# A change to a kernel

A Trainium2 kernel in raw Bass for eight cores. Each change is traced through the code before it is run; then its result is given, and at the end why.

## The inputs

From the reference program:

~~~python
D_MODEL = 1024
BATCH = 2
SEQ = 8192
DEPTH = 1
CHUNK = 64
N_LEFT_CHUNKS = 8
BAND = (N_LEFT_CHUNKS + 1) * CHUNK
MIX_WIDTH = D_MODEL
CONV_WIDTH = MIX_WIDTH // 2
ATTN_WIDTH = MIX_WIDTH - CONV_WIDTH
HEAD_DIM = 64
N_HEADS = ATTN_WIDTH // HEAD_DIM
CONV_KERNEL = 31
MAX_REL = 128
D_FF = 2816
FFN_CONV_KERNEL = 3
IN_COLS = 2 * CONV_WIDTH + 3 * ATTN_WIDTH
EPS = 1e-6
NEG_INF = -1e30
kernel_name = "chunk_causal_conformer_hybrid_block"
def setup_inputs(seed: int = 0) -> dict:
    key = jax.random.key(seed)
    ks = jax.random.split(key, 20)
    L = DEPTH
    nrm = jax.random.normal
    f32 = jnp.float32
    return {
        "x": nrm(ks[0], (BATCH, SEQ, D_MODEL), f32),
        "norm_mix_pre": 1.0 + 0.05 * nrm(ks[1], (L, D_MODEL), f32),
        "w_in": nrm(ks[2], (L, D_MODEL, IN_COLS), f32) * D_MODEL ** -0.5,
        "conv_dw_w": nrm(ks[3], (L, CONV_KERNEL, CONV_WIDTH), f32) * CONV_KERNEL ** -0.5,
        "conv_dw_b": 0.01 * nrm(ks[4], (L, CONV_WIDTH), f32),
        "conv_ln_g": 1.0 + 0.05 * nrm(ks[5], (L, CONV_WIDTH), f32),
        "conv_ln_b": 0.01 * nrm(ks[6], (L, CONV_WIDTH), f32),
        "rel_bias": 0.5 * nrm(ks[7], (L, N_HEADS, 2 * MAX_REL + 1), f32),
        "w_out": nrm(ks[8], (L, MIX_WIDTH, D_MODEL), f32) * MIX_WIDTH ** -0.5,
        "norm_mix_post": 1.0 + 0.05 * nrm(ks[9], (L, D_MODEL), f32),
        "norm_ffn_pre": 1.0 + 0.05 * nrm(ks[10], (L, D_MODEL), f32),
        "w_up": nrm(ks[11], (L, D_MODEL, 2 * D_FF), f32) * D_MODEL ** -0.5,
        "ffn_dw_w": nrm(ks[12], (L, FFN_CONV_KERNEL, 2 * D_FF), f32) * FFN_CONV_KERNEL ** -0.5,
        "ffn_dw_b": 0.01 * nrm(ks[13], (L, 2 * D_FF), f32),
        "w_down": nrm(ks[14], (L, D_FF, D_MODEL), f32) * D_FF ** -0.5,
        "norm_ffn_post": 1.0 + 0.05 * nrm(ks[15], (L, D_MODEL), f32),
    }
~~~

## The kernel

This version passes the check below. Parts that the changes do not touch are left out, as marked.

~~~python
import numpy as np
from contextlib import ExitStack
import concourse.bass as bass
import concourse.mybir as mybir
from concourse.bass_utils import run_bass_kernel_spmd
F32 = mybir.dt.float32
BF16 = mybir.dt.bfloat16
AF = mybir.ActivationFunctionType
ALU = mybir.AluOpType
D = 1024
NT = 21
NQ = 17
QC = NQ * 128
OWN = 2048
DFF = 2816
EPS = 1e-6
NB = 53200
GR = 128
FINE, FINE_END = 9216, 12288
NH = 260
NO = 257
class Sched:
    def __init__(self, nc, es):
        self.nc = nc
        self.es = es
        self.eng = {"pe": nc.tensor, "act": nc.scalar, "dve": nc.vector,
                    "pool": nc.gpsimd, "sp": nc.sync}
        self.sem = {e: es.enter_context(nc.semaphore("s_" + e)) for e in self.eng}
        self.cnt = {e: 0 for e in self.eng}
        self.known = {e: {} for e in self.eng}
        self.wr = {}
        self.rd = {}
# ... lines 33 to 35 left out
        self.cache = {}
        self.ninst = {e: 0 for e in self.eng}
    def cells(self, ap):
        if isinstance(ap, (str, tuple)):
# ... lines 40 to 48 left out
        off = (int(ap.offset) * esz) % row
        free = sorted([(s * esz, n) for s, n in dims[1:] if n > 1 and s != 0], reverse=True)
        runs = []
        def walk(o, d):
            span = sum(s * (n - 1) for s, n in d) + esz
            full = esz
            for s, n in d:
                full *= n
            if not d or full * 2 >= span or span <= 2 * GR:
                runs.append((o, o + span))
                return
            s, n = d[0]
            for i in range(n):
                walk(o + i * s, d[1:])
# ... lines 63 to 65 left out
        for a, b in runs:
            if name != "ps" and FINE <= a < b <= FINE_END:
                out.update(range(-b // 4, -a // 4))
                continue
            for c in range(a // g, (b - 1) // g + 1):
                out.add(("ps", c) if name == "ps" else c)
        out = list(out)
        self.cache[key] = out
        return out
    def _need(self, e, tok, out):
        if tok is None:
            return
        sem, name, val, peng = tok
        if peng == "pe" and e == "pe":
            return
        if self.known[e].get(name, 0) >= val:
            return
        cur = out.get(name)
        if cur is None or cur[2] < val:
            out[name] = tok
    def _emit_waits(self, e, need):
        kn = self.known[e]
        for name, tok in need.items():
            if kn.get(name, 0) >= tok[2]:
                continue
            self.eng[e].wait_ge(tok[0], tok[2])
            kn[name] = tok[2]
            for n, v in self.snap.get((name, tok[2]), {}).items():
                if kn.get(n, 0) < v:
                    kn[n] = v
    def _deps(self, e, rc, wc, extra=None):
# ... lines 97 to 99 left out
        for c in rc:
            self._need(e, self.wr.get(c), need)
            if isinstance(c, tuple) and c[0] == "ps":
                for t in self.rd.get(c, {}).values():
                    if t[3] != e:
# ... lines 105 to 110 left out
    def _record(self, tok, rc, wc):
        for c in rc:
            r = self.rd.get(c)
            if r is None:
                r = self.rd[c] = {}
            cur = r.get(tok[1])
            if cur is None or cur[2] < tok[2]:
                r[tok[1]] = tok
        for c in wc:
            self.wr[c] = tok
            self.rd[c] = {}
    def _cl(self, aps):
        out = []
        for a in aps:
            out += self.cells(a)
        return out
    def op(self, e, fn, reads=(), writes=()):
        rc, wc = self._cl(reads), self._cl(writes)
        self._deps(e, rc, wc)
        ins = fn(self.eng[e])
        self.cnt[e] += 1
        ins.then_inc(self.sem[e], 1)
        tok = (self.sem[e], "s_" + e, self.cnt[e], e)
        self.snap[(tok[1], tok[2])] = dict(self.known[e])
        self._record(tok, rc, wc)
        self.ninst[e] += 1
    def mm(self, fn, reads=(), writes=(), last=True):
        e = "pe"
        rc, wc = self._cl(reads), self._cl(writes)
        self._deps(e, rc, wc)
        ins = fn(self.eng[e])
        self.ninst[e] += 1
        tok = (self.sem[e], "s_pe", self.cnt[e] + 1, e)
        if last:
            self.cnt[e] += 1
            ins.then_inc(self.sem[e], 1)
            self.snap[(tok[1], tok[2])] = dict(self.known[e])
        self._record(tok, rc, wc)
    def dma(self, q, slot, fn, reads=(), writes=()):
        if slot not in self.dsem:
            self.dsem[slot] = [self.es.enter_context(self.nc.semaphore("d_" + slot)), 0]
        rc, wc = self._cl(reads), self._cl(writes)
        self._deps(q, rc, wc, self.dlast.get(slot))
        ins = fn(self.eng[q])
        ds = self.dsem[slot]
        ins.then_inc(ds[0], 16)
        ds[1] += 16
        tok = (ds[0], "d_" + slot, ds[1], None)
        self.dlast[slot] = tok
        self.snap[(tok[1], tok[2])] = dict(self.known[q])
        self._record(tok, rc, wc)
def cat(*lists):
    out = []
    for l in lists:
        out += list(l)
    return out
def build_program():
    nc = bass.Bass("TRN2", target_bir_lowering=False)
    dr = lambda name, shape, dt=F32, kind="ExternalInput": nc.dram_tensor(name, shape, dt, kind=kind).ap()
    xw = dr("xw", [NT * 128, D])
    flag_d = dr("flag", [128, 1])
    w_in_d = dr("w_in", [D, 2560])
    w_out_d = dr("w_out", [D, D])
    w_up_d = dr("w_up", [D, 2 * DFF])
    w_down_d = dr("w_down", [DFF, D])
    gvec_d = dr("gvec", [4, D])
    wsh_d = dr("wsh", [128, 1280])
    mexp_d = dr("mexp", [128, 128])
    smat_d = dr("smat", [128, 128])
    cvt_d = dr("cvt", [128, 40])
    fdw_d = dr("fdw", [128, 44 * 4])
    biasT_d = dr("biasT", [8, 128, 640])
    ident_d = dr("ident", [128, 128])
    out_d = dr("out", [OWN, D], F32, "ExternalOutput")
    h1s = nc.dram_tensor("h1s", [OWN, D], F32).ap()
    scr1 = nc.dram_tensor("scr1", [4, 128, 8, NH], BF16).ap()
    scr2 = nc.dram_tensor("scr2", [4, 8, 128, NO], F32).ap()
    with ExitStack() as es:
        S = Sched(nc, es)
        big = es.enter_context(nc.sbuf_tensor("big", [128, NB], F32))
        PS = es.enter_context(nc.psum_tensor("ps", [128, 8, 512], F32))
        def view(off, shape, dt):
            n = int(np.prod(shape))
            nb = n * (4 if dt == F32 else 2)
            assert off % 4 == 0 and nb % 4 == 0 and off + nb <= NB * 4, (off, nb)
            ap = big[:, off // 4:(off + nb) // 4]
            if dt != F32:
                ap = ap.bitcast(dt)
            if len(shape) == 2:
                ap = ap.rearrange("p (a b) -> p a b", a=shape[0])
            elif len(shape) == 3:
                ap = ap.rearrange("p (a b c) -> p a b c", a=shape[0], b=shape[1])
            return ap
        ident_f = view(0, [128], F32)
        ident_b = view(512, [128], BF16)
        smat = view(768, [128], BF16)
        gbA = view(1024, [1024], F32)
        gbB = view(5120, [1024], F32)
        cvt = view(9216, [40], F32)
        fdw = view(9600, [44, 4], F32)
        flag = view(10304, [1], F32)
        nh1 = view(10308, [1], F32)
        rden = view(10312, [8], F32)
        stat = view(10344, [448], F32)
        stat_i = [0]
        def newstat():
            i = stat_i[0]
            stat_i[0] += 1
            assert stat_i[0] <= 448
            return stat[:, i:i + 1]
        E = view(12288, [8, 1024], BF16)
        kT = view(28672, [4, 13 * 128], BF16)
        V1 = view(41984, [13, 8, 65], BF16)
        qT = [view(55552 + i * 4096, [4, 512], BF16) for i in range(2)]
        qh = view(63744, [4, 32], BF16)
        pT_ring = [view(64000 + i * 2048, [2, 512], BF16) for i in range(3)]
        attn_tok = view(70144, [4, 512], BF16)
        T = [view(64000 + i * 5120, [20, 16, 8], BF16) for i in range(4)]
        hin = view(84480, [4, 8, NH], BF16)
        conv_outT = view(74240, [4, OWN], BF16)
        attn_outT = view(90752, [4, OWN], BF16)
        attn_h = view(107136, [4, 32], BF16)
        conv_h = view(12264, [4, 2], BF16)
        hglu = view(108160, [4, 8, NH], BF16)
        cf = [view(108160 + i * 8320, [8, NO], F32) for i in range(4)]
        zst = [view(108160 + i * 8320, [8 * NO], F32) for i in range(4)]
        mvr = [view(142080 + i * 1152, [NO], F32) for i in range(2)]
        cb_ring = [view(144384 + i * 1152, [2, NO], BF16) for i in range(3)]
        csq_ring = [view(147840 + i * 1152, [2, NO], BF16) for i in range(3)]
        cs2 = [view(142080 + i * 4224, [8 * NO], BF16) for i in range(2)]
        etmp = [view(o, [640], F32) for o in (101120, 103680, 60032)]
        uT = {2: view(124800, [8, 512], BF16), 1: view(132992, [8, 128], BF16), 0: view(135040, [8, 512], BF16)}
        for i in range(3):
            uT[3 + i] = view(176256 + i * 8192, [8, 512], BF16)
        W_qkv = view(151680, [8, 1536], BF16)
        wsh = view(200832, [160, 8], BF16)
        mexp = view(203392, [16, 8], BF16)
        W_glu = view(12288, [8, 1024], BF16)
        xring = [view((28672, 64000)[i // 4] + i % 4 * 4096, [1024], F32) for i in range(8)]
        ubr = [view(45056 + i * 2048, [1024], BF16) for i in range(4)]
        sigr = [view(53248 + i * 2048, [512], F32) for i in range(2)]
        junk1 = view(57344, [1024], BF16)
        wst = [view(84480 + i * 4096, [1024], F32) for i in range(5)]
        W_out = view(151680, [8, 1024], BF16)
        xt4 = [view(168064 + i * 4096, [1024], F32) for i in range(3)]
        h1r4 = [view(180352 + i * 4096, [1024], F32) for i in range(4)]
        ub4 = [view((196736, 198784, 202880)[i], [1024], BF16) for i in range(3)]
        junk4 = view(200832, [1024], BF16)
        u2T = view(12288, [8, 2052], BF16)
        W_down = view(45184, [22, 1024], BF16)
        act = view(90240, [22, 1024], BF16)
        NRING, PF = 8, 6
        wring = [view(135296 + i * 2048, [8, 128], BF16) for i in range(NRING)]
        tA = [view(151680 + i * 4224, [1026], F32) for i in range(3)]
        tB = view(164352, [1024], F32)
        h1f = [view(168448 + i * 4096, [1024], F32) for i in range(2)]
        ot = [view(176640 + i * 4096, [1024], F32) for i in range(2)]
        junkF = view(184832, [1024], BF16)
        xsb = [view(186880 + i * 4224, [1026], F32) for i in range(2)]
        w_in_v = w_in_d.rearrange("(k p) c -> p k c", p=128)
        slot_of = lambda w: 12 if w == 0 else (w - 1) % 12
        psb = lambda b: PS[:, b, :]
        psb16 = lambda b: PS[:, b, :].bitcast(BF16)
        ring_i = [0]
        def nbank(n=6):
            i = ring_i[0] % n
            ring_i[0] += 1
            return i
        def rstd_from(ssq, out, n_feat, m=128):
            tmp = newstat()
            S.op("pool", lambda e: e.tensor_scalar(out=tmp[0:m, :], in0=ssq[0:m, :], scalar1=1.0 / n_feat, scalar2=EPS, op0=ALU.mult, op1=ALU.add),
                 [ssq], [tmp])
            S.op("pool", lambda e: e.tensor_tensor(out=out[0:m, :], in0=tmp[0:m, :], in1=nh1[0:m, :], op=ALU.pow), [tmp, nh1], [out])
        order = [5, 6, 7, 8, 4] + list(range(9, 21)) + [0, 1, 2, 3]
        pos = {w: i for i, w in enumerate(order)}
        grp_of = lambda w: 0 if w < 4 else (1 if w == 4 else 2 + (w - 5) // 4)
        g0_of = {0: 0, 1: 4, 2: 5, 3: 9, 4: 13, 5: 17}
        def x_dma(w, after=()):
            i = pos[w] % 8
            S.dma("sp", "xt%d" % i, lambda e: e.dma_start(out=xring[i], in_=xw[w * 128:(w + 1) * 128, :]), after, [xring[i]])
        def s1a(w):
            xt, ub = xring[pos[w] % 8], ubr[pos[w] % 4]
            ssq, r = newstat(), newstat()
            S.op("act", lambda e: e.activation(out=junk1, in_=xt, func=AF.Square, accum_out=ssq), [xt], [junk1, ssq])
            rstd_from(ssq, r, D)
            S.op("dve", lambda e: e.scalar_tensor_tensor(out=ub, in0=xt, scalar=r, in1=gbA, op0=ALU.mult, op1=ALU.mult),
                 [xt, r, gbA], [ub])
        def s1b(w):
            ub = ubr[pos[w] % 4]
            pt = psb16(6 + pos[w] % 2)
            for k in range(8):
                S.mm(lambda e, k=k: e.transpose(out=pt[:, k * 128:(k + 1) * 128], in_=ub[:, k * 128:(k + 1) * 128], identity=ident_b),
                     [ub[:, k * 128:(k + 1) * 128], ident_b], [pt], last=(k == 7))
        def s1c(w):
            pt = psb16(6 + pos[w] % 2)
            g = grp_of(w)
            j = w - g0_of[g]
            dst = uT[g][:, :, j * 128:(j + 1) * 128]
            S.op("act", lambda e: e.copy(out=dst, in_=pt.rearrange("p (k t) -> p k t", k=8)), [pt], [dst])
        S.op("pool", lambda e: e.memset(nh1, -0.5), [], [nh1])
        def wg_dma(k):
            S.dma("sp", "wg%d" % (k % 5), lambda e: e.dma_start(out=wst[k % 5], in_=w_in_v[:, k, 0:1024]), [], [wst[k % 5]])
        def wg_cast(k):
            S.op("dve", lambda e: e.tensor_copy(out=W_glu[:, k, :], in_=wst[k % 5]), [wst[k % 5]], [W_glu[:, k, :]])
        x_dma(order[0])
        S.dma("sp", "c_g0", lambda e: e.dma_start(out=gbA, in_=gvec_d[0:1, :].partition_broadcast(128)), [], [gbA])
        for w in order[1:4]:
            x_dma(w)
        S.dma("act", "c_id", lambda e: e.dma_start(out=ident_f, in_=ident_d), [], [ident_f])
        warm = newstat()
        S.op("act", lambda e: e.activation(out=warm, in_=nh1, func=AF.Square), [nh1], [warm])
        for k in range(5):
            wg_dma(k)
        S.op("dve", lambda e: e.tensor_copy(out=ident_b, in_=ident_f), [ident_f], [ident_b])
        for w in order[:4]:
            s1a(w)
        for w in order[:4]:
            s1b(w)
            s1c(w)
        for k in range(8):
            if k == 7:
                s1a(order[4])
            wg_cast(k)
            if k < 3:
                wg_dma(5 + k)
            if 1 <= k < 5:
                x_dma(order[3 + k])
        s1a(order[5])
        S.dma("act", "c_flag", lambda e: e.dma_start(out=flag, in_=flag_d), [], [flag])
        S.dma("act", "c_cvt", lambda e: e.dma_start(out=cvt, in_=cvt_d), [], [cvt])
        S.dma("act", "c_fdw", lambda e: e.dma_start(out=fdw, in_=fdw_d.rearrange("p (a b) -> p a b", a=44)), [], [fdw])
        for w in order[8:12]:
            x_dma(w)
        nxt = [12, 6, 6, 0]
        def adv_dma():
            if nxt[0] < len(order):
                x_dma(order[nxt[0]])
                nxt[0] += 1
        def adv_a():
            if nxt[1] < len(order):
                s1a(order[nxt[1]])
                nxt[1] += 1
        def hookfn(lim):
            def f():
                if nxt[2] < lim:
                    w = order[nxt[2]]
                    nxt[2] += 1
                    s1b(w)
                    s1c(w)
                    adv_a()
                    adv_dma()
                    if nxt[3] < 8:
                        k = nxt[3]
                        nxt[3] += 1
                        S.dma("pool", "wq%d" % k, lambda e: e.dma_start(out=W_qkv[:, k, :], in_=w_in_v[:, k, 1024:2560]), [], [W_qkv[:, k, :]])
            return f
        def glu(g, hook, first=False):
            lo = 96 if g == 1 else 0
            N = 32 if g == 1 else 512
            n0 = 0 if g == 1 else 4 + 64 * (g - 2)
            nn = N // 8
            rhs = lambda k: uT[g][:, k, lo:lo + N]
            def fin(c, bg, bv):
                sg = sigr[c % 2][:, :N]
                S.op("act", lambda e: e.activation(out=sg, in_=psb(bg)[:, :N], func=AF.Sigmoid), [psb(bg)], [sg])
                dst = hglu[:, c, :, n0:n0 + nn]
                S.op("dve", lambda e: e.tensor_tensor(out=dst, in0=psb(bv)[:, :N].rearrange("p (n s) -> p s n", s=8),
                                                      in1=sg.rearrange("p (n s) -> p s n", s=8), op=ALU.mult), [psb(bv), sg], [dst])
            def blk(col, b, ks):
                for k in ks:
                    S.mm(lambda e, k=k: e.matmul(psb(b)[:, :N], lhsT=W_glu[:, k, col:col + 128], rhs=rhs(k), start=(k == 0), stop=(k == 7)),
                         [W_glu[:, k, col:col + 128], rhs(k)], [psb(b)], last=(k == 7))
            cols = [((4 + c) * 128, c * 128) for c in range(4)]
            if first:
                banks = [nbank() for _ in range(6)]
                for k in range(8):
                    for j in range(6):
                        blk(cols[j // 2][j % 2], banks[j], [k])
                for w in order[4:6]:
                    s1b(w)
                for c in range(3):
                    fin(c, banks[2 * c], banks[2 * c + 1])
                for w in order[4:6]:
                    s1c(w)
                    adv_a()
                    adv_dma()
                cs_ = [3]
            else:
                cs_ = [0, 1, 2, 3]
            for c in cs_:
                bg, bv = nbank(), nbank()
                blk(cols[c][0], bg, range(8))
                if g != 1:
                    hook()
                blk(cols[c][1], bv, range(8))
                fin(c, bg, bv)
                if c % 2 == 0 or g == 1:
                    hook()
                if g == 5:
                    S.dma("sp", "hst%d" % c, lambda e, c=c: e.dma_start(out=scr1[c], in_=hglu[:, c, :, :]), [hglu[:, c, :, :]], [("scr1", c)])
                    S.dma("sp", "hld%d" % c, lambda e, c=c: e.dma_start(
                        out=hin[:, c, :, :], in_=scr1[c].rearrange("(b c) s n -> (c s) b n", c=16)), [("scr1", c)], [hin[:, c, :, :]])
        def build_T(cc):
            dst = T[cc % 4]
            S.op("dve", lambda e: e.tensor_tensor(out=dst, in0=wsh[:, cc * 20:(cc + 1) * 20, :].unsqueeze(2).to_broadcast([128, 20, 16, 8]),
                                                  in1=mexp.unsqueeze(1).to_broadcast([128, 20, 16, 8]), op=ALU.mult), [wsh, mexp], [dst])
        glu(2, hookfn(9), first=True)
        S.dma("pool", "c_wsh", lambda e: e.dma_start(out=wsh, in_=wsh_d.rearrange("p (a b) -> p a b", b=8)), [], [wsh])
        S.dma("pool", "c_mexp", lambda e: e.dma_start(out=mexp, in_=mexp_d.rearrange("p (a b) -> p a b", b=8)), [], [mexp])
        S.dma("pool", "c_smat", lambda e: e.dma_start(out=smat, in_=smat_d), [], [smat])
        glu(1, hookfn(9))
        while nxt[2] < 9:
            hookfn(9)()
        glu(3, hookfn(13))
        while nxt[2] < 13:
            hookfn(13)()
        glu(4, hookfn(17))
        while nxt[2] < 17:
            hookfn(17)()
        for h in range(3):
            S.dma("sp", "et%d" % h, lambda e, h=h: e.dma_start(out=etmp[h], in_=biasT_d[h]), [], [etmp[h]])
        glu(5, hookfn(21))
        while nxt[2] < 21:
            hookfn(21)()
        S.op("pool", lambda e: e.memset(V1[:, :, :, 64:65], 1.0), [], [V1])
        for a, b in ((0, 4), (12, 13)):
            S.op("pool", lambda e, a=a, b=b: e.tensor_scalar(out=V1[:, a:b, :, 64:65], in0=V1[:, a:b, :, 64:65], scalar1=flag, scalar2=1e-30,
                                                             op0=ALU.mult, op1=ALU.max), [V1[:, a:b, :, 64:65], flag], [V1[:, a:b, :, 64:65]])
        def build_E(h):
            et = etmp[h % 3]
            S.op("act", lambda e: e.activation(out=E[:, h, 0:640], in_=et, func=AF.Exp), [et], [E[:, h, 0:640]])
            if h + 3 < 8:
                S.dma("sp", "et%d" % (h % 3), lambda e: e.dma_start(out=et, in_=biasT_d[h + 3]), [], [et])
        def copy_E(h):
            S.op("dve", lambda e: e.tensor_copy(out=E[:, h, 640:1024], in_=E[:, h, 0:384]), [E[:, h, 0:384]], [E[:, h, 640:1024]])
        flip = [0, "alt", False]
        pend = []
        tick = [0]
        gen_i = [0]
        def evac(dst, src, eng=None):
            if eng is None:
                eng = ("dve", "act")[flip[0] % 2] if flip[1] == "alt" else flip[1]
                flip[0] += 1
            def go():
                if eng == "act":
                    S.op("act", lambda e: e.copy(out=dst, in_=src), [src], [dst])
                else:
                    S.op("dve", lambda e: e.tensor_copy(out=dst, in_=src), [src], [dst])
            if flip[2]:
                pend.append((4 + gen_i[0] % 2, go, tick[0]))
            else:
                go()
        def flush(age=0):
            while pend and pend[0][2] <= tick[0] - age:
                pend.pop(0)[1]()
        def proj(g, lo, N, col, bank):
            b = bank()
            for k in range(8):
                S.mm(lambda e, k=k: e.matmul(psb(b)[:, :N], lhsT=W_qkv[:, k, col:col + 128], rhs=uT[g][:, k, lo:lo + N], start=(k == 0), stop=(k == 7)),
                     [W_qkv[:, k, col:col + 128], uT[g][:, k, lo:lo + N]], [psb(b)], last=(k == 7))
            return b
        def qkv(g, bank, eng=None):
            nt = 1 if g == 1 else 4
            N = nt * 128
            w0 = g0_of[g]
            for c in range(4):
                b = proj(g, 0, N, 512 + c * 128, bank)
                if g == 0:
                    evac(kT[:, c, 12 * 128:13 * 128], psb(b)[:, 0:128], eng)
                    evac(kT[:, c, 0:384], psb(b)[:, 128:512], eng)
                else:
                    s = slot_of(w0) * 128
                    evac(kT[:, c, s:s + N], psb(b)[:, :N], eng)
                yield
            if g >= 1:
                for c in range(4):
                    if g == 1:
                        b = proj(g, 96, 32, c * 128, bank)
                        evac(qh[:, c, :], psb(b)[:, :32], eng)
                    else:
                        b = proj(g, 0, 512, c * 128, bank)
                        evac(qT[g % 2][:, c, :], psb(b)[:, :], eng)
                    yield
            if g == 4:
                S.op("pool", lambda e: e.memset(V1[:, 0:4, :, 64:65], 1.0), [], [V1[:, 0:4, :, 64:65]])
            for j in range(nt):
                b = bank()
                for k in range(8):
                    S.mm(lambda e, k=k: e.matmul(psb(b), lhsT=uT[g][:, k, j * 128:(j + 1) * 128], rhs=W_qkv[:, k, 1024:1536], start=(k == 0), stop=(k == 7)),
                         [W_qkv[:, k, 1024:1536], uT[g][:, k, j * 128:(j + 1) * 128]], [psb(b)], last=(k == 7))
                evac(V1[:, slot_of(w0 + j), :, 0:64], psb(b).rearrange("p (h d) -> p h d", h=8), eng)
                yield
        QL = 32
# ... lines 504 to 506 left out
        def halo_score(hp):
            px = pT_h[hp % 2]
            for hh in range(2):
                b = nbank()
                p0 = hh * 64
                for j in range(5):
                    kk = slot_of(4 - j) * 128
                    S.mm(lambda e, b=b, p0=p0, j=j, kk=kk: e.matmul(
                        psb(b)[:, j * QL:(j + 1) * QL], lhsT=kT[p0:p0 + 64, hp, kk:kk + 128], rhs=qh[p0:p0 + 64, hp, :],
                        start=(j == 0), stop=(j == 4), skip_group_check=True),
                         [kT[:, hp, kk:kk + 128], qh[:, hp, :]], [psb(b)], last=(j == 4))
                pxh = px[:, hh * 5 * QL:(hh + 1) * 5 * QL]
                S.op("act", lambda e, b=b, pxh=pxh: e.activation(out=pxh, in_=psb(b)[:, 0:5 * QL], func=AF.Exp, scale=0.125), [psb(b)], [px])
# ... lines 520 to 522 left out
        def halo_av(hp):
            b = nbank()
            px = pT_h[hp % 2]
            for hh in range(2):
                h = 2 * hp + hh
                for j in range(5):
                    S.mm(lambda e, hh=hh, h=h, j=j, b=b: e.matmul(
                        psb(b)[0:QL, hh * 65:hh * 65 + 65], lhsT=px[:, (hh * 5 + j) * QL:(hh * 5 + j + 1) * QL], rhs=V1[:, slot_of(4 - j), h, :],
                        start=(hh == 0 and j == 0), stop=(hh == 1 and j == 4), skip_group_check=True),
                         [px, V1[:, slot_of(4 - j), h, :]], [psb(b)], last=(j == 4 and hh == 1))
            ov = psb(b)[0:QL, 0:130].rearrange("p (h d) -> p h d", h=2)
            rd = rdh[0:QL, :]
            S.op("dve", lambda e: e.reciprocal(out=rd.unsqueeze(2), in_=ov[:, :, 64:65]), [psb(b)], [rd])
            dst = htok[0:QL, 2 * hp * 64:(2 * hp + 2) * 64]
            S.op("dve", lambda e: e.tensor_tensor(out=dst.rearrange("p (h d) -> p h d", h=2), in0=ov[:, :, 0:64],
                                                  in1=rd.unsqueeze(2).to_broadcast([QL, 2, 64]), op=ALU.mult), [psb(b), rd], [dst])
        def halo_out():
            b = nbank()
            for c in range(4):
                S.mm(lambda e, c=c: e.transpose(out=psb16(b)[:, c * QL:(c + 1) * QL], in_=htok[0:QL, c * 128:(c + 1) * 128],
                                                identity=ident_b[0:QL, 0:QL]), [htok, ident_b], [psb(b)], last=(c == 3))
            dst = attn_h
            S.op("dve", lambda e: e.tensor_copy(out=dst, in_=psb16(b)[:, 0:4 * QL].rearrange("p (c t) -> p c t", c=4)), [psb(b)], [dst])
        hcount = 0
        e_at = {3: 0, 5: 1, 7: 2, 11: 3, 13: 4, 15: 5, 17: 6, 19: 7}
        for g in (0, 1, 2):
            for _ in qkv(g, nbank):
                hcount += 1
                if hcount % 2 == 0 and hcount <= 8:
                    build_T(hcount // 2 - 1)
                if hcount in e_at:
# ... lines 554 to 561 left out
        def conv_stats(u):
            for j in range(2):
                blk = 2 * u + j
                for bank, src in ((6, cb_ring[u % 3]), (7, csq_ring[u % 3])):
                    S.mm(lambda e, bank=bank, src=src, j=j: e.matmul(psb(bank)[:, :NO], lhsT=smat, rhs=src[:, j, :], start=(blk == 0), stop=(blk == 31)),
                         [smat, src[:, j, :]], [psb(bank)], last=(j == 1))
        for u in range(16):
            cc = u // 4
            pr = u % 3
            for j in range(2):
                bl = (2 * u + j) % 8
                bt = (2 * u + j) % 4
                for m in range(5):
                    S.mm(lambda e, j=j, bl=bl, bt=bt, m=m: e.matmul(
                        PS[:, 2 * pr + j, (m // 4):NO], lhsT=T[u // 2 % 4][:, bt * 5 + m, :, :].rearrange("p c r -> p (c r)"),
                        rhs=hin[:, cc, bl, (3 - m if m < 4 else 0):(3 - m + NO if m < 4 else NO - 1)], start=(m == 0), stop=(m == 4)),
                         [T[u // 2 % 4][:, bt * 5 + m, :, :], hin[:, cc, bl, :]], [psb(2 * pr + j)], last=(j == 1 and m == 4))
            pp = PS[:, 2 * pr:2 * pr + 2, 0:NO]
            c2 = cf[cc][:, 2 * u % 8:2 * u % 8 + 2, :]
            S.op("dve", lambda e: e.tensor_tensor(out=c2, in0=pp, in1=cvt[:, 2 * u:2 * u + 2].unsqueeze(2).to_broadcast([128, 2, NO]), op=ALU.add),
                 [pp, cvt], [c2])
            for j in range(2):
                S.op("act", lambda e, j=j: e.activation(out=csq_ring[u % 3][:, j, :], in_=PS[:, 2 * pr + j, 0:NO], func=AF.Square,
                                                        bias=cvt[:, 2 * u + j:2 * u + j + 1]), [psb(2 * pr + j), cvt], [csq_ring[u % 3][:, j, :]])
            S.op("dve", lambda e: e.tensor_copy(out=cb_ring[u % 3], in_=c2), [c2], [cb_ring[u % 3]])
            if u % 2 == 1 and u // 2 + 4 < 8:
                build_T(u // 2 + 4)
            if u >= 2:
# ... lines 590 to 601 left out
        def center(q):
            z = cf[q // 2][:, 4 * (q % 2):4 * (q % 2) + 4, :]
            S.op("dve", lambda e: e.tensor_tensor(out=z, in0=z, in1=mean.unsqueeze(1).to_broadcast([128, 4, NO]), op=ALU.subtract), [z, mean], [z])
        def scale(q):
            z = cf[q // 2][:, 4 * (q % 2):4 * (q % 2) + 4, :]
            S.op("dve", lambda e: e.tensor_tensor(out=z, in0=z, in1=rstdv.unsqueeze(1).to_broadcast([128, 4, NO]), op=ALU.mult), [z, rstdv], [z])
        def z_store(cc):
            S.dma("sp", "cst%d" % cc, lambda e: e.dma_start(out=scr2[cc].rearrange("b q n -> q b n"), in_=cf[cc]),
                  [cf[cc]], [("scr2", cc)])
        def z_load(cc):
            S.dma("sp", "cld%d" % cc, lambda e: e.dma_start(out=zst[cc].rearrange("p (r n) -> p r n", r=8),
                                                            in_=scr2[cc].rearrange("b (c r) n -> (b c) r n", r=8)),
                  [("scr2", cc)], [zst[cc]])
        def silu(cc):
            for q in range(2):
                S.op("act", lambda e, q=q: e.activation(out=cs2[cc % 2][:, 4 * NO * q:4 * NO * (q + 1)], in_=zst[cc][:, 4 * NO * q:4 * NO * (q + 1)], func=AF.Silu,
                                                        scale=cvt[:, 32 + cc:33 + cc], bias=cvt[:, 36 + cc:37 + cc]),
                     [zst[cc], cvt], [cs2[cc % 2]])
        def reorder(cc):
            cv = cs2[cc % 2].rearrange("p (r n) -> p r n", r=8)
            for q in range(2):
                S.op("dve", lambda e, q=q: e.tensor_copy(out=conv_outT[:, cc, 1024 * q:1024 * (q + 1)].rearrange("p (n r) -> p n r", r=8),
                                                         in_=cv[:, :, 1 + 128 * q:129 + 128 * q].rearrange("p r n -> p n r")),
                     [cs2[cc % 2]], [conv_outT[:, cc, 1024 * q:1024 * (q + 1)]])
            S.op("dve", lambda e: e.tensor_copy(out=conv_h[:, cc, :].unsqueeze(2), in_=cv[:, 6:8, 0:1]), [cs2[cc % 2]], [conv_h[:, cc, :]])
        def silu_all():
            silu(0)
            silu(1)
            fill_now[0](2, "dve")
            reorder(0)
            for cc in range(1, 4):
                if cc < 3:
                    silu(cc + 1)
                fill_now[0](2, "dve")
                reorder(cc)
        hooks, late_hooks = {}, {}
        fill_now = [None]
        def at(step, f, *a, late=False):
            (late_hooks if late else hooks).setdefault(step, []).append(lambda: f(*a))
        CSTEP = [0, 1, 2, 3, 5, 6, 7, 8, 10, 11, 12, 13, 15, 16, 17, 18]
        for q in range(8):
            at(CSTEP[2 * q], center, q, late=True)
            at(CSTEP[2 * q + 1], scale, q, late=True)
        SIL = 32
        AGE = 2
# ... lines 647 to 652 left out
        def gbank():
            gen_i[0] += 1
            b = 4 + gen_i[0] % 2
            while any(x[0] == b for x in pend):
                pend.pop(0)[1]()
            return b
        PACKS = [(4, [(0, 0, 1), (5, 1, 3)]), (3, [(1, 0, 2), (6, 2, 2)]), (2, [(2, 0, 3), (7, 3, 1)]), (1, [(3, 0, 4)]), (0, [(4, 0, 4)])]
        atok = lambda h: attn_tok[:, :, h * 64:(h + 1) * 64]
        def atok_out(g, c, b=None):
            if b is None:
                b = gbank()
            for n in range(4):
                S.mm(lambda e, n=n: e.transpose(out=psb16(b)[:, n * 128:(n + 1) * 128], in_=attn_tok[:, n, c * 128:(c + 1) * 128], identity=ident_b),
                     [attn_tok[:, n, c * 128:(c + 1) * 128], ident_b], [psb(b)], last=(n == 3))
            dst = attn_outT[:, c, 512 * (g - 2):512 * (g - 1)]
            pend.append((b, lambda: S.op("dve", lambda e: e.tensor_copy(out=dst, in_=psb16(b)[:, 0:512]),
                                         [psb(b)], [dst]), tick[0]))
        def attention(g, filler, per, s0):
            for hp in range(4 if g < 5 else 3):
# ... lines 672 to 674 left out
            def fill(n, mode="act" if g == 2 else "alt"):
                flip[1], flip[2] = mode, True
                for _ in range(n):
                    next(filler, None)
                flip[2] = False
            fill_now[0] = fill
            def score(si):
# ... lines 682 to 684 left out
                for hh in range(2):
                    p0 = hh * 64
                    o_ = 0
                    for x, (j, i0, ni) in enumerate(segs):
                        kk = slot_of(n0 - 4 + j) * 128
                        S.mm(lambda e, hh=hh, p0=p0, kk=kk, o_=o_, i0=i0, ni=ni, x=x: e.matmul(
                            pp[:, hh, o_:o_ + ni * 128], lhsT=kT[p0:p0 + 64, hp, kk:kk + 128], rhs=qT[g % 2][p0:p0 + 64, hp, i0 * 128:(i0 + ni) * 128],
                            start=(x == 0), stop=(x == len(segs) - 1), skip_group_check=True),
                             [kT[:, hp, kk:kk + 128], qT[g % 2][:, hp, i0 * 128:(i0 + ni) * 128]], [pp[:, hh, :]],
                             last=(hh == 1 and x == len(segs) - 1))
                        o_ += ni * 128
            def av(si):
# ... lines 697 to 699 left out
                for hh in range(2):
                    h = 2 * hp + hh
                    x = 0
                    for (j, i0, ni) in segs:
                        for i in range(i0, i0 + ni):
                            S.mm(lambda e, hh=hh, h=h, x=x, i=i, j=j: e.matmul(
                                obank[hh][:, i * 65:i * 65 + 65], lhsT=pT[:, hh, x * 128:(x + 1) * 128], rhs=V1[:, slot_of(n0 - 4 + j), h, :],
                                start=(pk == 0 and x == 0), stop=(pk == 4 and x == 3), skip_group_check=True),
                                 [pT[:, hh, x * 128:(x + 1) * 128], V1[:, slot_of(n0 - 4 + j), h, :]], [obank[hh]], last=(x == 3))
                            x += 1
                if pk == 4:
                    ov = PS[:, 6:8, 0:260].rearrange("p h (n d) -> p h n d", n=4)
                    rd = rden.rearrange("p (h n) -> p h n", h=2).unsqueeze(3)
                    S.op("dve", lambda e: e.reciprocal(out=rd, in_=ov[:, :, :, 64:65]), obank, [rden])
                    dst = attn_tok[:, :, 2 * hp * 64:(2 * hp + 2) * 64]
                    S.op("dve", lambda e: e.tensor_tensor(out=dst.rearrange("p n (h d) -> p h n d", h=2), in0=ov[:, :, :, 0:64],
                                                          in1=rd.to_broadcast([128, 2, 4, 64]), op=ALU.mult), cat(obank, [rden]), [dst])
            score(0)
            score(1)
# ... lines 719 to 740 left out
        def per_a(si):
            return 3 if si < 0 else (1 if si % 2 == 0 else 0)
        def per_b(si):
            return 1 if si in (2, 5, 8, 11) else 0
        def per_c(si):
            return 1 if si >= 0 and si % 5 != 0 and si < 16 else 0
        attention(2, qkv(3, gbank), per_a, 0)
        attention(3, qkv(4, gbank), per_b, 20)
        attention(4, qkv(5, gbank), per_c, 40)
        w_out_v = w_out_d.rearrange("(k p) c -> p k c", p=128)
        for k in range(8):
            S.dma("pool", "wo%d" % k, lambda e, k=k: e.dma_start(out=W_out[:, k, :], in_=w_out_v[:, k, :]), [], [W_out[:, k, :]])
        S.dma("act", "c_g2", lambda e: e.dma_start(out=gbA, in_=gvec_d[2:3, :].partition_broadcast(128)), [], [gbA])
        S.dma("act", "c_g1", lambda e: e.dma_start(out=gbB, in_=gvec_d[1:2, :].partition_broadcast(128)), [], [gbB])
        attention(5, iter(()), lambda si: 0, 60)
        assert not hooks and not late_hooks
        w_up_v = w_up_d.rearrange("(k p) c -> p k c", p=128)
        w_down_v = w_down_d.rearrange("(f p) c -> p f c", p=128)
        seq = [(H, j, iv) for H in range(2) for j in range(22) for iv in range(2)]
        def load_wup(si):
            H, j, iv = seq[si]
            cbk = (22 + j) if iv else j
            sl = si % NRING
            S.dma("pool", "wup%d" % sl, lambda e: e.dma_start(out=wring[sl], in_=w_up_v[:, :, cbk * 128:(cbk + 1) * 128]), [], [wring[sl]])
        pair = lambda i: 2 * ((i + 1) % 3)
        rows = lambda i: 128 if i else 2
        def a4_s0(i):
            xt, m = xt4[i % 3], rows(i)
            src_x = xw[640 + 128 * (i - 1):640 + 128 * i, :] if i else xw[638:640, :]
            S.dma("sp", "xu%d" % (i % 3), lambda e: e.dma_start(out=xt[0:m, :], in_=src_x), [], [xt])
            for half in range(2):
                bk = pair(i) + half
                for k in range(8):
                    if i:
                        src = (conv_outT if k < 4 else attn_outT)[:, k % 4, 128 * (i - 1):128 * i]
                    else:
                        src = conv_h[:, k, :] if k < 4 else attn_h[:, k - 4, QL - 2:QL]
                    S.mm(lambda e, k=k, half=half, src=src, bk=bk: e.matmul(psb(bk)[0:m, :], lhsT=src, rhs=W_out[:, k, half * 512:(half + 1) * 512],
                                                                            start=(k == 0), stop=(k == 7)),
                         [src, W_out[:, k, half * 512:(half + 1) * 512]], [psb(bk)], last=(k == 7))
# ... lines 781 to 793 left out
        def a4_s2(i):
            m = rows(i)
            h1, ub = h1r4[i % 4][0:m, :], ub4[i % 3][0:m, :]
            if i >= 1:
                S.dma("sp", "h1w%d" % (i % 4), lambda e: e.dma_start(out=h1s[(i - 1) * 128:i * 128, :], in_=h1), [h1], [("h1s", i - 1)])
            ssq, r = newstat(), newstat()
            S.op("act", lambda e: e.activation(out=junk4[0:m, :], in_=h1, func=AF.Square, accum_out=ssq[0:m, :]), [h1], [junk4, ssq])
            rstd_from(ssq, r, D, m)
            S.op("dve", lambda e: e.scalar_tensor_tensor(out=ub, in0=h1, scalar=r[0:m, :], in1=gbA[0:m, :], op0=ALU.mult, op1=ALU.mult), [h1, r, gbA], [ub])
        def a4_s2b(i):
            m = rows(i)
            ub = ub4[i % 3][0:m, :]
            pt = psb16(6 + i % 2)
            for k in range(8):
                S.mm(lambda e, k=k: e.transpose(out=pt[:, k * 128:k * 128 + m], in_=ub[:, k * 128:(k + 1) * 128], identity=ident_b[0:m, 0:m]),
                     [ub, ident_b], [pt], last=(k == 7))
        def a4_s3(i):
            pt = psb16(6 + i % 2)
            ptv = pt.rearrange("p (k t) -> p k t", k=8)
            if i >= 1:
                dst = u2T[:, :, 2 + 128 * (i - 1):2 + 128 * i]
                S.op("act", lambda e: e.copy(out=dst, in_=ptv), [pt], [("u2", i)])
            else:
                S.op("act", lambda e: e.activation(out=u2T[:, :, 0:2], in_=ptv[:, :, 0:2], func=AF.Identity, scale=flag), [pt, flag], [u2T, ("u2", 0)])
        def a4_iter(t):
            if 0 <= t - 6 < NQ:
                a4_s3(t - 6)
            if 0 <= t - 5 < NQ:
                a4_s2b(t - 5)
            if 0 <= t - 3 < NQ:
                a4_s2(t - 3)
            if 0 <= t - 1 < NQ:
                a4_s1(t - 1)
            if t < NQ:
                a4_s0(t)
# ... lines 829 to 837 left out
        PU = [PS[:, 3 * i:3 * i + 3, :] for i in range(2)]
        PD = PS[:, 6:8, :]
# ... lines 840 to 851 left out
                S.dma("sp", "h1r%d" % (tile % 2), lambda e: e.dma_start(out=hr, in_=h1s[tile * 128:(tile + 1) * 128, :]), [("h1s", tile)], [hr])
# ... lines 853 to 860 left out
                S.dma("sp", "ow%d" % (tile % 2), lambda e: e.dma_start(out=out_d[tile * 128:(tile + 1) * 128, :], in_=oo), [oo], [("out", tile)])
# ... lines 862 to 924 left out
_CACHE = {}
# ... lines 926 to 943 left out
    cvt = np.ascontiguousarray(np.concatenate([cw] + [np.asarray(inp[k], f32)[0].reshape(4, 128).T for k in ("conv_ln_g", "conv_ln_b")], axis=1))
    fd = np.concatenate([np.asarray(inp["ffn_dw_w"], f32)[0], np.asarray(inp["ffn_dw_b"], f32)], axis=0)
    fdw = np.ascontiguousarray(fd.reshape(4, 44, 128).transpose(2, 1, 0)).reshape(128, 176)
# ... lines 947 to 981 left out
~~~

## The check

Each version is built for the chip and then run in the instruction-level simulator with its race detector on. The run must end, and the outputs must be finite and agree with the reference within bounds. A version can fail by a data race, a semaphore race, a deadlock, NaN or inf, wrong values, a read of memory that it has not written, or a refusal by the build. The simulator fills memory that was never written with NaN and refuses most reads of bytes that still belong to an earlier tile.

## Change 1, to the kernel above

~~~diff
--- before.py
+++ after.py
@@ -250,7 +250,7 @@
         ubr = [view(45056 + i * 2048, [1024], BF16) for i in range(4)]
         sigr = [view(53248 + i * 2048, [512], F32) for i in range(2)]
         junk1 = view(57344, [1024], BF16)
-        wst = [view(84480 + i * 4096, [1024], F32) for i in range(5)]
+        wst = [view(o, [1024], F32) for o in (84480, 88576, 92672, 96768, 100864, 80384, 143232, 147328)]
         W_out = view(151680, [8, 1024], BF16)
         xt4 = [view(168064 + i * 4096, [1024], F32) for i in range(3)]
         h1r4 = [view(180352 + i * 4096, [1024], F32) for i in range(4)]
@@ -281,7 +281,7 @@
             S.op("pool", lambda e: e.tensor_scalar(out=tmp[0:m, :], in0=ssq[0:m, :], scalar1=1.0 / n_feat, scalar2=EPS, op0=ALU.mult, op1=ALU.add),
                  [ssq], [tmp])
             S.op("pool", lambda e: e.tensor_tensor(out=out[0:m, :], in0=tmp[0:m, :], in1=nh1[0:m, :], op=ALU.pow), [tmp, nh1], [out])
-        order = [5, 6, 7, 8, 4] + list(range(9, 21)) + [0, 1, 2, 3]
+        order = [5, 6, 7, 8, 9, 10, 11, 12, 4] + list(range(13, 21)) + [0, 1, 2, 3]
         pos = {w: i for i, w in enumerate(order)}
         grp_of = lambda w: 0 if w < 4 else (1 if w == 4 else 2 + (w - 5) // 4)
         g0_of = {0: 0, 1: 4, 2: 5, 3: 9, 4: 13, 5: 17}
@@ -301,47 +301,68 @@
             for k in range(8):
                 S.mm(lambda e, k=k: e.transpose(out=pt[:, k * 128:(k + 1) * 128], in_=ub[:, k * 128:(k + 1) * 128], identity=ident_b),
                      [ub[:, k * 128:(k + 1) * 128], ident_b], [pt], last=(k == 7))
-        def s1c(w):
+        def s1c(w, eng="act"):
             pt = psb16(6 + pos[w] % 2)
             g = grp_of(w)
             j = w - g0_of[g]
             dst = uT[g][:, :, j * 128:(j + 1) * 128]
-            S.op("act", lambda e: e.copy(out=dst, in_=pt.rearrange("p (k t) -> p k t", k=8)), [pt], [dst])
+            if eng == "act":
+                S.op("act", lambda e: e.copy(out=dst, in_=pt.rearrange("p (k t) -> p k t", k=8)), [pt], [dst])
+            else:
+                S.op("dve", lambda e: e.tensor_copy(out=dst, in_=pt.rearrange("p (k t) -> p k t", k=8)), [pt], [dst])
         S.op("pool", lambda e: e.memset(nh1, -0.5), [], [nh1])
         def wg_dma(k):
-            S.dma("sp", "wg%d" % (k % 5), lambda e: e.dma_start(out=wst[k % 5], in_=w_in_v[:, k, 0:1024]), [], [wst[k % 5]])
+            S.dma("sp", "wg%d" % k, lambda e: e.dma_start(out=wst[k], in_=w_in_v[:, k, 0:1024]), [], [wst[k]])
         def wg_cast(k):
-            S.op("dve", lambda e: e.tensor_copy(out=W_glu[:, k, :], in_=wst[k % 5]), [wst[k % 5]], [W_glu[:, k, :]])
-        x_dma(order[0])
-        S.dma("sp", "c_g0", lambda e: e.dma_start(out=gbA, in_=gvec_d[0:1, :].partition_broadcast(128)), [], [gbA])
-        for w in order[1:4]:
+            S.op("dve", lambda e: e.tensor_copy(out=W_glu[:, k, :], in_=wst[k]), [wst[k]], [W_glu[:, k, :]])
+        gcols = [((4 + c) * 128, c * 128) for c in range(4)]
+        fbanks = list(range(6))
+        def glu_first(ks, part):
+            c0, N = ((0, 256), (256, 256), (0, 512))[part]
+            for k in ks:
+                for j in range(6):
+                    col = gcols[j // 2][j % 2]
+                    b = fbanks[j]
+                    S.mm(lambda e, k=k, b=b, col=col: e.matmul(psb(b)[:, c0:c0 + N], lhsT=W_glu[:, k, col:col + 128], rhs=uT[2][:, k, c0:c0 + N],
+                                                               start=(k == 0 and part == 0), stop=(k == 7), skip_group_check=True),
+                         [W_glu[:, k, col:col + 128], uT[2][:, k, c0:c0 + N]], [psb(b)], last=(k == 7))
+        S.dma("act", "c_g0", lambda e: e.dma_start(out=gbA, in_=gvec_d[0:1, :].partition_broadcast(128)), [], [gbA])
+        for w in order[:4]:
             x_dma(w)
         S.dma("act", "c_id", lambda e: e.dma_start(out=ident_f, in_=ident_d), [], [ident_f])
         warm = newstat()
         S.op("act", lambda e: e.activation(out=warm, in_=nh1, func=AF.Square), [nh1], [warm])
-        for k in range(5):
+        for k in range(8):
             wg_dma(k)
+        for w in order[4:8]:
+            x_dma(w)
         S.op("dve", lambda e: e.tensor_copy(out=ident_b, in_=ident_f), [ident_f], [ident_b])
-        for w in order[:4]:
-            s1a(w)
-        for w in order[:4]:
-            s1b(w)
-            s1c(w)
-        for k in range(8):
-            if k == 7:
-                s1a(order[4])
+        s1a(order[0])
+        s1b(order[0])
+        s1a(order[1])
+        s1c(order[0])
+        s1b(order[1])
+        s1a(order[2])
+        s1c(order[1])
+        wg_cast(0)
+        s1b(order[2])
+        s1a(order[3])
+        s1c(order[2])
+        glu_first([0], 0)
+        wg_cast(1)
+        s1b(order[3])
+        s1c(order[3])
+        glu_first([1], 0)
+        wg_cast(2)
+        glu_first([2], 0)
+        glu_first(range(3), 1)
+        for k in range(3, 8):
             wg_cast(k)
-            if k < 3:
-                wg_dma(5 + k)
-            if 1 <= k < 5:
-                x_dma(order[3 + k])
-        s1a(order[5])
-        S.dma("act", "c_flag", lambda e: e.dma_start(out=flag, in_=flag_d), [], [flag])
-        S.dma("act", "c_cvt", lambda e: e.dma_start(out=cvt, in_=cvt_d), [], [cvt])
-        S.dma("act", "c_fdw", lambda e: e.dma_start(out=fdw, in_=fdw_d.rearrange("p (a b) -> p a b", a=44)), [], [fdw])
+        glu_first(range(3, 8), 2)
+        s1a(order[4])
         for w in order[8:12]:
             x_dma(w)
-        nxt = [12, 6, 6, 0]
+        nxt = [12, 8, 4, 0]
         def adv_dma():
             if nxt[0] < len(order):
                 x_dma(order[nxt[0]])
@@ -356,9 +377,10 @@
                     w = order[nxt[2]]
                     nxt[2] += 1
                     s1b(w)
-                    s1c(w)
-                    adv_a()
-                    adv_dma()
+                    s1c(w, "dve" if lim == 8 and nxt[2] % 2 == 0 else "act")
+                    if lim > 8:
+                        adv_a()
+                        adv_dma()
                     if nxt[3] < 8:
                         k = nxt[3]
                         nxt[3] += 1
@@ -380,20 +402,17 @@
                 for k in ks:
                     S.mm(lambda e, k=k: e.matmul(psb(b)[:, :N], lhsT=W_glu[:, k, col:col + 128], rhs=rhs(k), start=(k == 0), stop=(k == 7)),
                          [W_glu[:, k, col:col + 128], rhs(k)], [psb(b)], last=(k == 7))
-            cols = [((4 + c) * 128, c * 128) for c in range(4)]
+            cols = gcols
             if first:
-                banks = [nbank() for _ in range(6)]
-                for k in range(8):
-                    for j in range(6):
-                        blk(cols[j // 2][j % 2], banks[j], [k])
-                for w in order[4:6]:
-                    s1b(w)
-                for c in range(3):
-                    fin(c, banks[2 * c], banks[2 * c + 1])
-                for w in order[4:6]:
-                    s1c(w)
-                    adv_a()
-                    adv_dma()
+                fin(0, 0, 1)
+                fin(1, 2, 3)
+                s1a(order[5])
+                fin(2, 4, 5)
+                for w in order[6:8]:
+                    s1a(w)
+                S.dma("act", "c_flag", lambda e: e.dma_start(out=flag, in_=flag_d), [], [flag])
+                S.dma("act", "c_cvt", lambda e: e.dma_start(out=cvt, in_=cvt_d), [], [cvt])
+                S.dma("act", "c_fdw", lambda e: e.dma_start(out=fdw, in_=fdw_d.rearrange("p (a b) -> p a b", a=44)), [], [fdw])
                 cs_ = [3]
             else:
                 cs_ = [0, 1, 2, 3]
@@ -414,16 +433,19 @@
             dst = T[cc % 4]
             S.op("dve", lambda e: e.tensor_tensor(out=dst, in0=wsh[:, cc * 20:(cc + 1) * 20, :].unsqueeze(2).to_broadcast([128, 20, 16, 8]),
                                                   in1=mexp.unsqueeze(1).to_broadcast([128, 20, 16, 8]), op=ALU.mult), [wsh, mexp], [dst])
-        glu(2, hookfn(9), first=True)
+        glu(2, hookfn(8), first=True)
         S.dma("pool", "c_wsh", lambda e: e.dma_start(out=wsh, in_=wsh_d.rearrange("p (a b) -> p a b", b=8)), [], [wsh])
         S.dma("pool", "c_mexp", lambda e: e.dma_start(out=mexp, in_=mexp_d.rearrange("p (a b) -> p a b", b=8)), [], [mexp])
         S.dma("pool", "c_smat", lambda e: e.dma_start(out=smat, in_=smat_d), [], [smat])
-        glu(1, hookfn(9))
-        while nxt[2] < 9:
-            hookfn(9)()
+        while nxt[2] < 8:
+            hookfn(8)()
+        for _ in range(4):
+            adv_a()
+            adv_dma()
         glu(3, hookfn(13))
         while nxt[2] < 13:
             hookfn(13)()
+        glu(1, hookfn(13))
         glu(4, hookfn(17))
         while nxt[2] < 17:
             hookfn(17)()
~~~

### Trace

1. Hunks in order.
- `wst`: five staging slots become eight, at bytes 84480, 88576, 92672, 96768, 100864, 80384, 143232 and 147328.
- `order`: tile 4 moves to position 8, behind 9..12.
- `s1c` gains a DVE form.
- `wg_dma`/`wg_cast` lose `% 5`, so semaphores `d_wg5`..`d_wg7` are new.
- `glu_first` is new: banks 0..5, three column parts.
- `c_g0` moves to the act queue; the prologue is interleaved; `nxt` becomes `[12, 8, 4, 0]`.
- `hookfn` skips the advances when `lim` is 8.
- The `first` branch of `glu` now only runs `fin` and `s1a`; the loads of flag, cvt and fdw move there.
- `glu(1)` moves behind `glu(3)`, and four advances are added before `glu(3)`.

2. Does a new `wst` slot overlap something live? Each takes 4096 bytes. Slot 5 is 80384..84480; `xring[7]` ends at 64000+16384 = 80384. Slot 6 starts at 143232, where `uT[0]` ends (135040+8192). Slot 7 ends at 151424, below `W_qkv` at 151680. Slot 4 ends at 104960, below `hglu` at 108160. `T[3]`, `mvr`, `cb_ring`, `csq_ring`, `etmp[0]` and `hin` share these bytes but are written later, and `S.op`/`S.dma` take dependencies from byte cells, not names. All new starts are multiples of 128 and of 4. Closed.

3. The semaphores: one per slot, each now used once, +16. Printed slots plus five engine semaphores come to roughly 90, against the 256 on the core, of which some are reserved. Slots in left-out lines are not counted, but the change adds only three.

4. Is an x tile overwritten early or read unloaded? `order[0..3]` load slots 0..3 and `order[4..7]` slots 4..7. `order[8:12]` reload slots 0..3 after `s1a` of `order[0..3]` has been recorded, so the DMA waits on those reads. The four added advances run `s1a(order[8..11])` from slots 0..3 and load `order[12..15]` into 4..7, whose `s1a` calls (one before `glu`, three inside it) are already emitted. In `glu(3)` the first hook runs `s1a(order[12])` from slot 4 and loads `order[16]` into slot 0, already consumed. Last, `order[20]` takes slot 4 after `s1a(order[12])`. Consistent.

5. `ubr` has four slots, by `pos % 4`. `s1a(order[4])` writes slot 0 after `s1b(order[0])`. `nxt[1]` stays four ahead of `nxt[2]` once the added advances bring 8 to 12; the hook at `nxt[2]` = 8 runs `s1b(order[8])` on slot 0 before `s1a(order[12])` refills it. During the `lim` 8 hooks no advance occurs, and slots 0..3 hold `order[4..7]`. Every transpose reads its own tile.

6. Are the groups complete when `glu` reads them? Before `glu(3)`, the while loop reaches `nxt[2]` = 8, so `order[4..7]` = 9..12 are in `uT[3]`. `glu(3)` has six hook calls; five bring `nxt[2]` to 13: tiles 4, 13, 14, 15, 16. Then `glu(1)` finds `uT[1]` written and `glu(4)` finds 13..16. `order[13..16]` = 17..20 precede `glu(5)`. `glu(1)` fills `hglu` columns 0..3 before the `hst` stores of `glu(5)`. The `W_qkv` hooks number four, then five: all eight k are loaded.

7. Does the split accumulation in `glu_first` lose a partial sum? For bank b, `start=(k == 0 and part == 0)` is true once, on columns 0..255. By the Trainium skill's PSUM page that first matmul clears the written bits of the whole 2 KiB bank, over all four quadrants here since 128 partitions are written. Parts k=1,2 add into 0..255. Part 1, k=0 finds columns 256..511 clear and overwrites; k=1,2 add. Part 2 adds k=3..7 over all 512. No second start reaches banks 0..5, because transposes use banks 6 and 7. Each column gets k=0..7 exactly once. `skip_group_check=True` is passed, and 512 fp32 columns fill exactly one bank.

8. Are the operands of `glu_first` ready? Part 0 reads `uT[2]` columns 0..255, from `s1c(order[0])` and `s1c(order[1])`, and `W_glu` k from `wg_cast(k)`, emitted earlier each time: cast 0, 1, 2 before k=0, 1, 2. Part 1 reads columns 256..511 after `s1c(order[2])` and `s1c(order[3])`. Casts 3..7 precede part 2.

9. Could a missing increment hang a waiter? Matmuls with k<7 record token `cnt + 1` without incrementing. A waiter emitted before the next increment could block PE. Between `glu_first([0], 0)` and the last transpose of `order[3]` only `wg_cast(1)` is emitted, writing `W_glu` k=1, which is 2048 bytes from k=0. After that transpose, casts 2..7 write k values not yet read. `s1c(order[3])` follows its own transposes' increment and writes columns 384..511; each k-run is 256 bytes on a 128 boundary (124800 = 975·128), disjoint from part 0's columns. No wait falls on a pending token. k=7 increments for each of six banks, so `fin` waits for a real final value. The TensorE page says matmuls complete in program order, so an earlier token met by a transpose's increment is sound.

10. Transpose banks: positions 0..3 use 6, 7, 6, 7. `s1b(order[2])` follows `s1c(order[0])`; `s1b(order[3])` follows `s1c(order[1])`. In the `lim` 8 hooks each `s1c` directly follows its `s1b`, and bank reuse waits on the recorded ACT or DVE read. The DVE copy reads bf16 PSUM and writes bf16 SBUF; the PSUM page allows reads of any dtype. Closed.

11. `nbank` no longer advances by six, but six is its modulus, so c=3 still gets banks 0 and 1, whose `fin(0, 0, 1)` reads precede it. `sigr[0]` is reused for c=2 behind recorded reads.

12. Moved loads: `gbA` is still written before the first `s1a`; flag, cvt and fdw are first read well after `glu(2)`. `newstat` calls are unchanged in number: 21 `s1a` calls still. Parts of `_deps` and `cells` are left out; the printed token rules are relied on.

13. Every wait targets something emitted earlier, so emission order is itself a valid execution and no cycle appears. The riskiest new access is part 1's accumulate without a start on columns 256..511, closed by `start=(k == 0 and part == 0)` clearing the whole bank. No fault was found; a pass is forecast.

Verdict before the run: it passes the check (chance of passing: 91 in 100).

### Result

The version passed the check.

## Why change 1 passed

A near version read memory that it had not written, or went out of bounds:

~~~text
RuntimeError: Attempt to read data for sbuf tensor big (id: 6) accessed memory that's uninitialized
~~~

From that version to this one:

~~~diff
--- before.py
+++ after.py
@@ -302,10 +302,13 @@
                 S.mm(lambda e, k=k: e.transpose(out=pt[:, k * 128:(k + 1) * 128], in_=ub[:, k * 128:(k + 1) * 128], identity=ident_b),
                      [ub[:, k * 128:(k + 1) * 128], ident_b], [pt], last=(k == 7))
-        def s1c(w):
+        def s1c(w, eng="act"):
             pt = psb16(6 + pos[w] % 2)
             g = grp_of(w)
             j = w - g0_of[g]
             dst = uT[g][:, :, j * 128:(j + 1) * 128]
-            S.op("act", lambda e: e.copy(out=dst, in_=pt.rearrange("p (k t) -> p k t", k=8)), [pt], [dst])
+            if eng == "act":
+                S.op("act", lambda e: e.copy(out=dst, in_=pt.rearrange("p (k t) -> p k t", k=8)), [pt], [dst])
+            else:
+                S.op("dve", lambda e: e.tensor_copy(out=dst, in_=pt.rearrange("p (k t) -> p k t", k=8)), [pt], [dst])
         S.op("pool", lambda e: e.memset(nh1, -0.5), [], [nh1])
         def wg_dma(k):
@@ -343,14 +346,16 @@
         s1c(order[1])
         wg_cast(0)
+        s1b(order[2])
         s1a(order[3])
-        glu_first(range(3), 0)
-        s1b(order[2])
         s1c(order[2])
-        for k in range(1, 4):
-            wg_cast(k)
+        glu_first([0], 0)
+        wg_cast(1)
         s1b(order[3])
         s1c(order[3])
+        glu_first([1], 0)
+        wg_cast(2)
+        glu_first([2], 0)
         glu_first(range(3), 1)
-        for k in range(4, 8):
+        for k in range(3, 8):
             wg_cast(k)
         glu_first(range(3, 8), 2)
@@ -373,7 +378,8 @@
                     nxt[2] += 1
                     s1b(w)
-                    s1c(w)
-                    adv_a()
-                    adv_dma()
+                    s1c(w, "dve" if lim == 8 and nxt[2] % 2 == 0 else "act")
+                    if lim > 8:
+                        adv_a()
+                        adv_dma()
                     if nxt[3] < 8:
                         k = nxt[3]
@@ -434,4 +440,7 @@
         while nxt[2] < 8:
             hookfn(8)()
+        for _ in range(4):
+            adv_a()
+            adv_dma()
         glu(3, hookfn(13))
         while nxt[2] < 13:
~~~

The place most easily broken is the order in which `W_glu` is cast and read. `Sched` only knows accesses already emitted: `_deps` looks up `self.wr.get(c)`, so a matmul emitted before the cast that fills its cells finds no writer to wait on. This rule comes from the code.

The near version emitted `wg_cast(0)`, then `glu_first(range(3), 0)`, and only afterwards `for k in range(1, 4): wg_cast(k)`. Its matmuls for k=1 and k=2 therefore read `W_glu[:, 1, :]` and `W_glu[:, 2, :]` with no cast to wait for. The message reports uninitialized bytes in `big` but names no instruction or view; the k=1 slice is the likely first one.

Here each step has its cast in front: `wg_cast(0)` before `glu_first([0], 0)`, `wg_cast(1)` before `glu_first([1], 0)`, `wg_cast(2)` before `glu_first([2], 0)`, and casts 3 to 7 before `glu_first(range(3, 8), 2)`. The columns are ready too: `s1c(order[0])` and `s1c(order[1])` precede part 0, and `s1c(order[2])` and `s1c(order[3])` precede part 1.

The accumulation holds because each bank has one start, at `k == 0 and part == 0`. The PSUM page of the Trainium skill says it clears the written bits of the whole bank, so part 1 first overwrites columns 256 to 511.

The trace in hindsight. The forecast was right. Step 8 decided it: "cast 0, 1, 2 before k=0, 1, 2" is exactly the order the near version lacked. The recount covers the slot bytes in step 2, the ring slots in steps 4 and 5, the six hook calls in step 6, the column parts in step 7 and the 21 `s1a` calls in step 12. The pass settles, in the simulator, the doubt about tokens recorded ahead of their increment (step 9) and the reuse of `wst` bytes (step 2). Steps 2, 9 and 13 lean on partly left-out `cells` and `_deps`, which only step 12 says. A run on a chip: not run.

To carry over. When a prologue is interleaved under a tracker that sees only earlier emissions, check for every k that the cast filling a weight slice is emitted before the matmul that reads it.
